# A change to a kernel

A Trainium2 kernel in Tile for eight cores. Each change is traced through the code before it is run; then its result is given, and at the end why.

## The inputs

From the reference program:

~~~python
D_MODEL = 1024
BATCH = 1
SEQ = 1024
DEPTH = 1
CTX_LEN = 256
GRID_W = 64
POOL_WIDTH = D_MODEL
POOL_GROUPS = 4
POOL_GROUP_DIM = POOL_WIDTH // POOL_GROUPS
POOL_WINDOWS = (2, 4, 8, 16)
N_HEADS = 16
QK_NOPE = 128
QK_ROPE = 64
V_DIM = 128
Q_LORA = 256
KV_LORA = 128
MLA_WIDTH = N_HEADS * V_DIM
ROPE_THETA = 10000.0
Q_BLOCK = 128
NORM_EPS = 1e-6
IN_SPLITS = (POOL_WIDTH, POOL_WIDTH, Q_LORA, KV_LORA + QK_ROPE, MLA_WIDTH, D_MODEL, D_MODEL)
IN_WIDTH = sum(IN_SPLITS)
kernel_name = "hybrid_pool_mla_prefix_dit_block"
_drawn_inputs = setup_float32
def setup_float32(seed: int = 0) -> dict:
    key = jax.random.key(0)
    ks = jax.random.split(key, 20)
    f32 = jnp.float32
    n = lambda k, shape, s: jax.random.normal(k, shape, f32) * s
    return {
        "x": n(ks[0], (BATCH, SEQ, D_MODEL), 1.0),
        "c": n(ks[1], (BATCH, D_MODEL), 1.0),
        "ctx": n(ks[2], (BATCH, CTX_LEN, D_MODEL), 1.0),
        "c_ctx": n(ks[3], (D_MODEL,), 1.0),
        "ada_w": n(ks[4], (DEPTH, D_MODEL, 3 * D_MODEL), D_MODEL ** -0.5),
        "ada_b": n(ks[5], (DEPTH, 3 * D_MODEL), 0.02),
        "norm_g": 1.0 + n(ks[6], (DEPTH, D_MODEL), 0.05),
        "w_in": n(ks[7], (DEPTH, D_MODEL, IN_WIDTH), D_MODEL ** -0.5),
        "b_gate": n(ks[8], (DEPTH, 2 * D_MODEL), 0.02),
        "w_pool": n(ks[9], (DEPTH, POOL_GROUPS, POOL_GROUP_DIM, POOL_GROUP_DIM), POOL_GROUP_DIM ** -0.5),
        "pool_scale": 1.0 + n(ks[10], (DEPTH, POOL_WIDTH), 0.1),
        "q_norm_g": 1.0 + n(ks[11], (DEPTH, Q_LORA), 0.05),
        "w_qb": n(ks[12], (DEPTH, Q_LORA, N_HEADS * (QK_NOPE + QK_ROPE)), Q_LORA ** -0.5),
        "kv_norm_g": 1.0 + n(ks[13], (DEPTH, KV_LORA), 0.05),
        "w_kvb": n(ks[14], (DEPTH, KV_LORA, N_HEADS * (QK_NOPE + V_DIM)), KV_LORA ** -0.5),
        "w_proj_pool": n(ks[15], (DEPTH, POOL_WIDTH, D_MODEL), POOL_WIDTH ** -0.5),
        "w_proj_mla": n(ks[16], (DEPTH, MLA_WIDTH, D_MODEL), MLA_WIDTH ** -0.5),
        "w_out": n(ks[17], (DEPTH, D_MODEL, D_MODEL), D_MODEL ** -0.5),
        "final_g": 1.0 + n(ks[18], (D_MODEL,), 0.05),
    }
def setup_float32(seed=0):
    import zlib
    import numpy as np
    out = dict(_drawn_inputs(seed))
    spreads = {}
    factors = {'ctx': 8.0,
     'ada_b': 4.093,
     'norm_g': 2.679,
     'b_gate': 8.0,
     'q_norm_g': 8.0,
     'kv_norm_g': 8.0}
    for name, (base, spread) in spreads.items():
        noise = np.random.default_rng([zlib.crc32(name.encode()), seed]).standard_normal(out[name].shape)
        drawn = base * np.exp(spread * noise) if base else spread * noise
        out[name] = __import__('jax').numpy.asarray(drawn.astype(out[name].dtype))
    for name, factor in factors.items():
        out[name] = (out[name] * factor).astype(out[name].dtype)
    return out
def setup_inputs():
    return {k: jnp.asarray(v).astype(jnp.bfloat16) for k, v in setup_float32(0).items()}
~~~

## The kernel

This version passes the check below. Parts that the changes do not touch are left out, as marked.

~~~python
import contextlib
import numpy as np
from concourse import mybir
import concourse.bass as bass
from concourse.libnrt import PhysicalAddress
from concourse.masks import make_identity
from concourse.replica_groups import get_dma_mask_from_physical, logical_to_physical_core_id
F32 = mybir.dt.float32
BF = mybir.dt.bfloat16
F16 = mybir.dt.float16
AF = mybir.ActivationFunctionType
ALU = mybir.AluOpType
AX = mybir.AxisListType
GROUPS = [list(range(8))]
SYNC = (mybir.DependencyClass.Sync, mybir.DependencyReason.DATA)
def input_shard_spec():
    cores = ("core_a", "core_b", "hbm")
    return {
        "ctx": (None, cores, None),
        "ada_w": (None, None, cores),
        "ada_b": (None, cores),
    }
def _tables():
    grid_w, half = 64, 32
    t_row = np.repeat(np.arange(16, dtype=np.float32), grid_w)
    t_col = np.tile(np.arange(grid_w, dtype=np.float32), 16)
# ... lines 27 to 31 left out
    tab = np.zeros((8, 128, 1040), np.float16)
# ... lines 33 to 55 left out
def kernel(tc, ins, outs):
    with contextlib.ExitStack() as es:
        E = mybir.EngineType
        es.enter_context(tc.manual_schedule(engines={E.PE, E.DVE, E.Activation, E.SP, E.Pool}))
        _body(tc, ins, outs, es)
def _body(tc, ins, outs, es):
# ... lines 62 to 67 left out
    wp = es.enter_context(tc.sbuf_pool(name="wp", bufs=6))
    at = es.enter_context(tc.sbuf_pool(name="at", bufs=2))
    a1 = es.enter_context(tc.sbuf_pool(name="a1", bufs=1))
    psr = es.enter_context(tc.psum_pool(name="psr", bufs=1))
    es0 = contextlib.ExitStack()
    ps0 = es0.enter_context(tc.psum_pool(name="ps0", bufs=5))
    def s_tile(shape, dt, name):
        return ps0.tile(shape, dt, name=name, tag="s")
    vec = sb.tile([16, 128], BF, name="vec")
    vec1 = sb.tile([11, 128], BF, name="vec1")
    vec2 = sb.tile([11, 128], BF, name="vec2")
    def rows(ap):
        return ap.rearrange("(k p) -> k p", p=128)
    nc.sync.dma_start(out=vec[0:8, :], in_=rows(ins["c"][0]))
    nc.scalar.dma_start(out=vec[8:16, :], in_=rows(ins["c_ctx"]))
    ada = wp.tile([128, 8, 384], BF, name="ada", tag="wch")
# ... lines 84 to 86 left out
    xh = sb.tile([48, 1024], BF, name="xh")
    nc.scalar.dma_start(out=xh[0:32, :], in_=ins["ctx"][0])
    pid = nc.sync.partition_id()
    xo = sb.tile([128, 1024], BF, name="xo")
# ... lines 91 to 94 left out
    wqkv = wp.tile([128, 8, 448], BF, name="wqkv", tag="wch")
    nc.sync.dma_start(out=wqkv[:, 0:4, :], in_=w_in[:, 0:4, 2048:2496])
    idb = sb.tile([128, 128], BF, name="idb")
    make_identity(nc, idb[:])
    mhalf = sb.tile([128, 4], F32, name="mhalf")
    nc.gpsimd.memset(mhalf[:], -0.5)
    warm = sb.tile([128, 1], F32, name="warm")
# ... lines 102 to 104 left out
    idh = sb.tile([128, 128], F16, name="idh")
    nc.vector.tensor_copy(idh[:], idb[:])
    st = sb.tile([128, 8], F32, name="st")
    nc.vector.memset(st[:], 1.0)
    s3 = sb.tile([128, 4], F32, name="s3")
    nc.vector.memset(s3[:], 1.0)
    ones_b = sb.tile([128, 128], BF, name="ones_b")
    nc.vector.memset(ones_b[:], 1.0)
    ones_h = sb.tile([128, 128], F16, name="ones_h")
# ... lines 114 to 117 left out
    qrp = sb.tile([128, 16, 128], F16, name="qrp")
    cka = sb.tile([128, 10, 129], F16, name="cka")
    nc.gpsimd.memset(qrp[:], 0.0)
    nc.gpsimd.memset(cka[:, :, 128:129], 1.0)
    def dummies(n):
        pdm = psr.tile([128, 384], F32, name="pdm", tag="f")
        for _ in range(n):
            nc.tensor.matmul(pdm[:], lhsT=ones_b[:], rhs=ada[:, 0, :], start=True, stop=True, skip_group_check=True)
    pv = s_tile([128, 16], BF, "pv")
    nc.tensor.transpose(pv[:], vec[:], idb[0:16, 0:16])
    vc = sb.tile([128, 16], F32, name="vc")
    nc.vector.tensor_copy(vc[:], pv[:])
    th = sb.tile([128, 16], F32, name="th")
    nc.scalar.activation(th[:], vc[:], AF.Tanh, scale=0.5)
    nc.vector.tensor_scalar(th[:], th[:], 0.5, 0.5, ALU.mult, ALU.add)
    sc = sb.tile([128, 2, 8], F16, name="sc")
# ... lines 134 to 136 left out
    vc1 = sb.tile([128, 11], F32, name="vc1")
# ... lines 138 to 144 left out
    adm = sb.tile([128, 3, 2], F32, name="adm")
# ... lines 146 to 148 left out
    vc2 = sb.tile([128, 11], F32, name="vc2")
    ps_half = sb.tile([128, 8], F32, name="ps_half")
    dummies(7)
    junk = sb.tile([128, 1024], BF, name="junk")
    junk2 = sb.tile([48, 1024], BF, name="junk2")
    nc.scalar.activation(junk[:], xo[:], AF.Square, scale=1.0 / 32, accum_out=st[:, 0:1])
    adg = sb.tile([128, 8, 6], F32, name="adg")
# ... lines 156 to 165 left out
    dgx = sb.tile([128, 128], F16, name="dgx")
    nc.vector.tensor_scalar(dgx[:], idh[:], st[:, 2:3], None, ALU.mult)
    dgh = sb.tile([48, 48], F16, name="dgh")
# ... lines 169 to 172 left out
    for ks in ((0, 1, 2), (3, 4, 5, 6), (7,)):
        t = s_tile([128, len(ks), 128], F32, "pxo") if len(ks) > 1 else psr.tile([128, 1, 128], F32, name="pxo7", tag="sm")
# ... lines 175 to 180 left out
    def held(dma, src):
        tc.add_manual_dep(dma.ins, src.ins.name, mybir.DependencyInfo(*SYNC), reason="exchange goes first")
    held(nc.sync.dma_start(out=wqkv[:, 4:8, :], in_=w_in[:, 4:8, 2048:2496]), adm_i)
    tab = sb.tile([128, 1040], F16, name="tab")
    nc.sync.dma_start(out=tab[:], in_=d_tab[bass.ds(pid, 1)].rearrange("r p t -> (r p) t"))
    wqbt, wkvt = [], []
    for g in range(4):
        t = sb.tile([128, 2, 768], BF, name=f"wqb{g}")
        wqbt.append(t)
        t = sb.tile([128, 1024], BF, name=f"wkv{g}")
        wkvt.append(t)
    def load_g(g):
        d1 = nc.sync.dma_start(out=wqbt[g][:], in_=w_qb[:, :, g * 768:(g + 1) * 768])
        d2 = nc.sync.dma_start(out=wkvt[g][:], in_=ins["w_kvb"][0][:, g * 1024:(g + 1) * 1024])
        return [d1, d2]
    load_g(0)
    load_g(1)
    W = {}
    def load_w(nm, col, k0, dst=None, after=None, ah=0):
        t = dst if dst is not None else wp.tile([128, 8, 512], BF, name="wch", tag="wch")
        src = ins[nm][0].rearrange("(k p) c -> p k c", p=128)[:, k0:k0 + 8, col:col + 512]
        for hh in range(2):
            d = nc.sync.dma_start(out=t[:, hh * 4:(hh + 1) * 4, :], in_=src[:, hh * 4:(hh + 1) * 4, :])
            if after is not None and hh == ah:
                held(d, after)
        W[(nm, col, k0)] = t
    qan = sb.tile([128, 256], F16, name="qan")
    qaT = sb.tile([128, 2, 128], F16, name="qaT")
    qnT = sb.tile([128, 16, 128], F16, name="qnT", tag="A")
    qtT = sb.tile([128, 16, 128], F16, name="qtT")
    wkT = sb.tile([128, 16, 128], BF, name="wkT", tag="G")
    wqr = sb.tile([128, 2, 16, 64], BF, name="wqr", tag="B")
    qraw = sb.tile([128, 8, 128], F16, name="qraw", tag="D")
    rtmp = sb.tile([128, 8, 128], F16, name="rtmp", tag="E")
    ctmp = sb.tile([128, 8, 128], F16, name="ctmp", tag="F")
    bg = sb.tile([16, 128], BF, name="bg")
    bgT = sb.tile([128, 16], F32, name="bgT")
    fg = sb.tile([1, 1024], BF, name="fg")
    rot_t = tab[:, 384:512]
    def q0(g):
        hs = slice(g * 4, g * 4 + 4)
        for k in range(2):
            nc.gpsimd.tensor_copy(wqr[:, k, hs], wqbt[g][:, k, :].rearrange("p (h c) -> p h c", c=192)[:, :, 128:192])
    def qA(g, alloc, copy):
        pw = alloc([128, 4, 128], BF, "pw")
        for j in range(4):
            nc.tensor.transpose(pw[:, j, :], wkvt[g][:, j * 256:j * 256 + 128], idb[:])
        copy(wkT[:, g * 4:g * 4 + 4, :], pw[:])
    def qB(g, alloc, copy):
        pn = alloc([128, 4, 128], F32, "pn")
        for j in range(4):
            for k in range(2):
                nc.tensor.matmul(pn[:, j, :], lhsT=wqbt[g][:, k, j * 192:j * 192 + 128], rhs=qaT[:, k, :],
                                 start=(k == 0), stop=(k == 1))
        copy(qnT[:, g * 4:g * 4 + 4, :], pn[:])
    def qC(g, alloc):
        pr = alloc([128, 2, 128], F32, "pr")
        for j in range(2):
            for k in range(2):
                nc.tensor.matmul(pr[:, j, :], lhsT=wqr[:, k, g * 4 + 2 * j:g * 4 + 2 * j + 2, :].rearrange("p a c -> p (a c)"),
                                 rhs=qaT[:, k, :], start=(k == 0), stop=(k == 1))
        nc.scalar.copy(qraw[:, g * 2:g * 2 + 2, :], pr[:])
    def qD(g, alloc):
        pt = alloc([128, 4, 128], F32, "pt")
        for j in range(4):
            h = g * 4 + j
            nc.tensor.matmul(pt[:, j, :], lhsT=wkT[:, h, :], rhs=qnT[:, h, :], start=True, stop=True)
        nc.scalar.copy(qtT[:, g * 4:g * 4 + 4, :], pt[:])
    def qE_mm(g, alloc):
        gs = slice(g * 2, g * 2 + 2)
        prr = alloc([128, 2, 128], F32, "prr")
        nc.tensor.matmul(prr[:], lhsT=rot_t, rhs=qraw[:, gs, :], start=True, stop=True)
        return prr
    def qE_ev(g, prr, eng):
        gs = slice(g * 2, g * 2 + 2)
        cosb = tab[:, 128:256].unsqueeze(1).to_broadcast([128, 2, 128])
        sinb = tab[:, 256:384].unsqueeze(1).to_broadcast([128, 2, 128])
        eng.tensor_tensor(ctmp[:, gs, :], qraw[:, gs, :], cosb, ALU.mult)
        nc.vector.tensor_tensor(rtmp[:, gs, :], prr[:], sinb, ALU.mult)
        qv = qrp[:].rearrange("p (a two) t -> p a two t", two=2)
        eng.tensor_tensor(qv[0:64, gs, 0, :], ctmp[0:64, gs, :], rtmp[0:64, gs, :], ALU.add)
        eng.tensor_tensor(qv[64:128, gs, 1, :], ctmp[64:128, gs, :], rtmp[64:128, gs, :], ALU.add)
    def qE(g, alloc, eng):
        qE_ev(g, qE_mm(g, alloc), eng)
    kall = sb.tile([128, 8, 320], F16, name="kall")
    with tc.collective(replica_groups=GROUPS, shared_outs=[kall[:]], sems=1) as cc:
        AB = sb.tile([128, 2, 8, 2], F32, name="AB")
        nc.vector.scalar_tensor_tensor(AB[:, 0], av[:, 8:16, :], 1.0,
                                       vc1[:, 0:8].unsqueeze(2).to_broadcast([128, 8, 2]), ALU.add, ALU.mult)
        nc.vector.tensor_copy(AB[:, 1], av[:, 0:8, :])
        hx = sb.tile([128, 8, 176], F16, name="hx")
        for k in range(3):
            nc.vector.tensor_scalar(hx[:, k, 8:136], pxo[k], AB[:, 0, k, 0:1], AB[:, 1, k, 0:1], ALU.mult, ALU.add)
        for k in range(3, 8):
            nc.scalar.activation(hx[:, k, 8:136], pxo[k], AF.Identity, bias=AB[:, 1, k, 0:1], scale=AB[:, 0, k, 0:1])
        tmpc = sb.tile([128, 8, 48], F32, name="tmpc")
        nc.vector.tensor_tensor(tmpc[:, :, 0:32], pxh[:, :, 0:32], AB[:, 0, :, 1:2].to_broadcast([128, 8, 32]), ALU.mult)
        nc.vector.tensor_tensor(hx[:, :, 144:176], tmpc[:, :, 0:32], AB[:, 1, :, 1:2].to_broadcast([128, 8, 32]), ALU.add)
        pq = s_tile([128, 192], F32, "pq")
        for n, k in enumerate((0, 3, 1, 4, 2, 5, 6, 7)):
            nc.tensor.matmul(pq[:], lhsT=hx[:, k, 8:136], rhs=wqkv[:, k, 256:448], start=(n == 0), stop=(n == 7))
        pc = s_tile([32, 192], F32, "pc")
# ... lines 283 to 287 left out
        pay = sb.tile([128, 256], F16, name="pay")
        payc = sb.tile([32, 256], F16, name="payc")
        krr = sb.tile([128, 64], F32, name="krr")
        r3 = sb.tile([128, 3], F32, name="r3")
        nc.scalar.activation(junk[:, 0:128], pq[:, 0:128], AF.Square, scale=128 ** -0.5, accum_out=s3[:, 0:1])
        nc.vector.tensor_copy(krr[:], pq[:, 128:192])
        t1 = sb.tile([128, 64], F32, name="t1")
        t2 = sb.tile([128, 64], F32, name="t2")
        kv4 = krr[:].rearrange("p (s h j) -> p s h j", s=2, h=2)
        sn4 = tab[:, 64:128].rearrange("p (s h j) -> p s h j", s=2, h=2)
        t24 = t2[:].rearrange("p (s h j) -> p s h j", s=2, h=2)
        nc.vector.tensor_tensor(t1[:], krr[:], tab[:, 0:64], ALU.mult)
        nc.vector.tensor_scalar(s3[:, 0:1], s3[:, 0:1], 1e-6, None, ALU.add)
        nc.gpsimd.tensor_tensor(r3[:, 0:1], s3[:, 0:1], mhalf[:, 0:1], ALU.pow)
        nc.vector.tensor_tensor(t24[:, :, 0, :], kv4[:, :, 1, :], sn4[:, :, 0, :], ALU.mult)
        nc.vector.tensor_tensor(t24[:, :, 1, :], kv4[:, :, 0, :], sn4[:, :, 1, :], ALU.mult)
        nc.vector.tensor_tensor(pay[:, 128:192], t1[:], t2[:], ALU.add)
        nc.vector.tensor_copy(pay[:, 0:128], pq[:, 0:128])
        nc.scalar.activation(junk[0:32, 0:128], pc[:, 0:128], AF.Square, scale=128 ** -0.5, accum_out=s3[0:32, 1:2])
        nc.vector.tensor_scalar(s3[:, 1:2], s3[:, 1:2], 1e-6, None, ALU.add)
        nc.gpsimd.tensor_tensor(r3[:, 1:2], s3[:, 1:2], mhalf[:, 0:1], ALU.pow)
        nc.vector.tensor_copy(pay[:, 192:256], pay[:, 128:192])
        nc.scalar.copy(payc[:, 0:192], pc[:])
        nc.scalar.copy(payc[:, 192:256], payc[:, 128:192])
        nc.scalar.activation(junk[:, 0:256], pqq[:], AF.Square, scale=1.0 / 16, accum_out=s3[:, 2:3])
        dgk = sb.tile([128, 128], F16, name="dgk")
        nc.vector.tensor_scalar(dgk[:], idh[:], r3[:, 0:1], None, ALU.mult)
        nc.vector.tensor_scalar(s3[:, 2:3], s3[:, 2:3], 1e-6, None, ALU.add)
        nc.gpsimd.tensor_tensor(r3[:, 2:3], s3[:, 2:3], mhalf[:, 0:1], ALU.pow)
        dgc = sb.tile([32, 32], F16, name="dgc")
        nc.vector.tensor_scalar(dgc[:], idh[0:32, 0:32], r3[0:32, 1:2], None, ALU.mult)
        ppr = s_tile([128, 160], F32, "ppr")
        ppt = s_tile([128, 160], F32, "ppt")
# ... lines 321 to 324 left out
        mine = sb.tile([128, 2, 160], F16, name="mine")
# ... lines 326 to 334 left out
        dgq = sb.tile([128, 128], F16, name="dgq")
# ... lines 336 to 340 left out
        for j in range(2):
            nc.vector.tensor_scalar(qaT[:, j, :], pqa[:, j, :], vc2[:, j:j + 1], None, ALU.mult)
        qA(1, s_tile, nc.vector.tensor_copy)
        qB(0, s_tile, nc.scalar.copy)
        qC(0, s_tile)
        qB(1, s_tile, nc.vector.tensor_copy)
# ... lines 347 to 349 left out
        qD(1, s_tile)
        qE(1, s_tile, nc.gpsimd)
        cc.wait_inc(cc.sems[0], inc, acquire=[kall[:]])
    mb = tab[:, 1024:1040].unsqueeze(1).to_broadcast([128, 8, 16])
    nc.vector.tensor_tensor(tmpc[:, :, 32:48], pxh[:, :, 32:48], AB[:, 0, :, 0:1].to_broadcast([128, 8, 16]), ALU.mult)
    nc.gpsimd.tensor_tensor(tmpc[:, :, 32:48], tmpc[:, :, 32:48], AB[:, 1, :, 0:1].to_broadcast([128, 8, 16]), ALU.add)
    nc.gpsimd.tensor_tensor(hx[:, :, 0:8], tmpc[:, :, 32:40], mb[:, :, 0:8], ALU.mult)
    nc.gpsimd.tensor_tensor(hx[:, :, 136:144], tmpc[:, :, 40:48], mb[:, :, 8:16], ALU.mult)
    load_w("w_in", 2496, 0, after=mine_i, ah=1)
    load_g(2)
# ... lines 360 to 365 left out
    wpool = sb.tile([128, 4, 2, 256], BF, name="wpool")
    nc.sync.dma_start(out=wpool[:], in_=ins["w_pool"][0].rearrange("g (k p) d -> p g k d", p=128))
    load_w("w_in", 1536, 0)
    wo = [sb.tile([128, 8, 512], BF, name=f"wo{i}") for i in range(2)]
# ... lines 370 to 379 left out
    kcx = sb.tile([128, 2, 2, 128], F16, name="kcx")
    kal4 = kall[:].rearrange("p r (a t) -> p a r t", a=2)
    for a in range(2):
        nc.scalar.copy(kcx[:, a].rearrange("p b t -> p (b t)").rearrange("p (r t) -> p r t", t=32),
                       kal4[:, a, :, 128:160])
    def key(a, kt):
        return kall[:, kt, a * 160:a * 160 + 128] if kt < 8 else kcx[:, a, kt - 8, :]
    es0.close()
    psS = es.enter_context(tc.psum_pool(name="psS", bufs=1, reuse_waits="tile"))
    S = psS.tile([128, 2, 10, 128], F32, name="S")
    Sbank = S[:].rearrange("p a k q -> p (a k q)")
    zT = sb.tile([128, 16, 128], BF, name="zT")
    gm2 = sb.tile([128, 16, 128], BF, name="gm2")
    gp2 = sb.tile([128, 8, 128], BF, name="gp2")
    H = {}
    def scores(h):
        for kt in (range(10) if h % 2 == 0 else (2, 3, 4, 5, 6, 7, 8, 9, 0, 1)):
            shared = (kt >= 8) if h % 2 == 0 else (kt < 2)
            for a, q in enumerate((qtT, qrp)):
                m = nc.tensor.matmul(S[:, h % 2, kt, :], lhsT=key(a, kt), rhs=q[:, h, :], start=(a == 0), stop=(a == 1), skip_group_check=True)
                if h and not shared:
                    for d in (H[h - 1]["dmax"], H[h - 1]["dsub"]):
                        tc.declare_no_dep(m.ins, d.ins, reason="other banks")
    def d_max(h):
        mx = at.tile([128, 128], BF, name="mx", tag="mx")
        d = nc.vector.tensor_reduce(mx[:], S[:, h % 2].rearrange("p k q -> p q k"), axis=AX.X, op=ALU.max)
        H[h] = dict(mx=mx, dmax=d)
        return d
    def p_maxT(h):
        pm = psr.tile([128, 128], BF, name="pm", tag="sm")
        nc.tensor.transpose(pm[:], H[h]["mx"][:], idb[:])
        H[h]["pm"] = pm
    def d_maxT(h):
        pm = H[h]["pm"]
        nm = at.tile([128, 1], F32, name="nm", tag="nm")
        nc.vector.reduce_max(nm[:], pm[:], axis=AX.X)
        D = at.tile([128, 128], BF, name="D", tag="D")
        nc.vector.tensor_scalar(D[:], idb[:], nm[:], None, ALU.mult)
        H[h]["D"] = D
    def p_bcast(h):
        pb = psr.tile([128, 128], F32, name="pb", tag="sm")
        nc.tensor.matmul(pb[:], lhsT=ones_b[:], rhs=H[h]["D"][:], start=True, stop=True)
        mbc = at.tile([128, 128], F32, name="mbc", tag="mbc")
        nc.scalar.copy(mbc[:], pb[:])
        H[h]["mbc"] = mbc
    def d_sub(h):
        sx = at.tile([128, 10, 128], F32, name="sx", tag="sx")
        H[h]["dsub"] = nc.vector.tensor_tensor(sx[:], S[:, h % 2], H[h]["mbc"][:].unsqueeze(1).to_broadcast([128, 10, 128]), ALU.subtract)
        H[h]["sx"] = sx
        return H[h]["dsub"]
    def a_exp(h):
        P = at.tile([128, 10, 128], BF, name="P", tag="P")
        nc.scalar.activation(P[:], H[h]["sx"][:], AF.Exp, scale=192 ** -0.5)
        H[h]["P"] = P
    def p_pv(h):
        po = psr.tile([128, 129], F32, name="po", tag="po")
        for kt in range(10):
            nc.tensor.matmul(po[:], lhsT=H[h]["P"][:, kt, :], rhs=cka[:, kt, :], start=(kt == 0), stop=(kt == 9))
        H[h]["po"] = po
    def d_rcp(h):
        ri = at.tile([128, 1], F32, name="ri", tag="ri")
        nc.vector.reciprocal(ri[:], H[h]["po"][:, 128:129])
        H[h]["ri"] = ri
    def a_oc(h):
        ri = H[h]["ri"]
        oc = at.tile([128, 128], F16, name="oc", tag="oc")
        nc.scalar.activation(oc[:], H[h]["po"][:, 0:128], AF.Copy, scale=ri[:])
        H[h]["oc"] = oc
    def p_oT(h):
        poT = psr.tile([128, 128], F16, name="poT", tag="sm")
        nc.tensor.transpose(poT[:], H[h]["oc"][:], idh[:])
        H[h]["poT"] = poT
    def a_oT(h):
        poT = H[h]["poT"]
        ocT = at.tile([128, 128], F16, name="ocT", tag="ocT")
        nc.scalar.copy(ocT[:], poT[:])
        H[h]["ocT"] = ocT
    def p_wv(h):
        pz = psr.tile([128, 128], F32, name="pz", tag="sm")
        g, j = h // 4, h % 4
        nc.tensor.matmul(pz[:], lhsT=wkvt[g][:, j * 256 + 128:j * 256 + 256], rhs=H[h]["ocT"][:], start=True, stop=True)
        H[h]["pz"] = pz
    def d_z(h):
        nc.vector.scalar_tensor_tensor(zT[:, h, :], H[h]["pz"][:], 0.5, gm2[:, h, :], ALU.mult, ALU.mult)
    def f_alloc(shape, dt, name):
        return psr.tile(shape, dt, name=name, tag="f")
    def f_gate(dst, base, g):
        w = W[("w_in", base, 0)]
        box = {}
        def mm(j, k):
            def go():
                if not box:
                    box["p"] = f_alloc([128, 4, 128], F32, "pg")
                nc.tensor.matmul(box["p"][:, j, :], lhsT=w[:, k, j * 128:(j + 1) * 128], rhs=hx[:, k, 8:136],
                                 start=(k == 0), stop=(k == 7))
            return go
        def evac():
            tg = at.tile([128, 4, 128], F16, name="tg", tag="tg")
            xg = at.tile([128, 4, 128], F16, name="xg", tag="xg")
            nc.scalar.activation(tg[:], box["p"][:], AF.Tanh, scale=0.5)
            nc.scalar.copy(xg[:], box["p"][:])
            nc.gpsimd.tensor_tensor(tg[:], tg[:], xg[:], ALU.mult)
            nc.gpsimd.tensor_tensor(dst[:, g * 4:(g + 1) * 4, :], tg[:], xg[:], ALU.add)
        return [mm(j, k) for j in range(4) for k in range(8)], evac
    uT = sb.tile([128, 8, 144], F32, name="uT")
    dT = sb.tile([128, 8, 128], F16, name="dT")
    zpT = sb.tile([128, 8, 128], BF, name="zpT")
    def pool_part(g):
        src = uT[:, 2 * g:2 * g + 2, :]
        width = 144
        for lv in range(g + 1):
            step = 1 << lv
            dst = a1.tile([128, 2, 144], F32, name=f"pl{lv % 2}", tag=f"pl{lv % 2}")
            width -= step
            nc.gpsimd.tensor_tensor(dst[:, :, 0:width], src[:, :, 0:width], src[:, :, step:step + width], ALU.add)
            src = dst
        o = 8 - (1 << g)
        m = a1.tile([128, 2, 128], F32, name="plm", tag="plm")
        cb = tab[:, 512 + g * 128:640 + g * 128].unsqueeze(1).to_broadcast([128, 2, 128])
        nc.gpsimd.tensor_tensor(m[:], src[:, :, o:o + 128], cb, ALU.mult)
        nc.gpsimd.tensor_tensor(dT[:, 2 * g:2 * g + 2, :], m[:], uT[:, 2 * g:2 * g + 2, 8:136], ALU.subtract)
    def f_u(tiles):
        box = {}
        def mm(n, ct, k):
            def go():
                if not box:
                    box["p"] = f_alloc([128, len(tiles), 144], F32, "pu")
                w = W[("w_in", 512 * (ct // 4), 0)]
                c0 = (ct % 4) * 128
                nc.tensor.matmul(box["p"][:, n, :], lhsT=w[:, k, c0:c0 + 128], rhs=hx[:, k, 0:144],
                                 start=(k == 0), stop=(k == 7))
            return go
        def evac():
            nc.scalar.copy(uT[:, tiles[0]:tiles[-1] + 1, :], box["p"][:])
            for g in range(4):
                if 2 * g + 1 in tiles:
                    pool_part(g)
        return [mm(n, ct, k) for n, ct in enumerate(tiles) for k in range(8)], evac
    def f_pool(hf):
        box = {}
        def mm(j, k):
            def go():
                if not box:
                    box["p"] = psr.tile([128, 4, 128], F32, name="pp", tag="po")
                g, e = (hf * 4 + j) // 2, j % 2
                nc.tensor.matmul(box["p"][:, j, :], lhsT=wpool[:, g, k, e * 128:(e + 1) * 128], rhs=dT[:, 2 * g + k, :],
                                 start=(k == 0), stop=(k == 1))
            return go
        def evac():
            for j in range(4):
                ct = hf * 4 + j
                nc.vector.scalar_tensor_tensor(zpT[:, ct, :], box["p"][:, j, :], ps_half[:, ct:ct + 1], gp2[:, ct, :], ALU.mult, ALU.mult)
        return [mm(j, k) for j in range(4) for k in range(2)], evac
    late = {}
    def lazy(name, shape, dt, tag):
        if name not in late:
            late[name] = sb.tile(shape, dt, name=name, tag=tag)
        return late[name]
    def f_m(i):
        w = W[("w_in", 4544 + 512 * i, 0)]
        box = {}
        def mm(j, k):
            def go():
                if not box:
                    box["p"] = f_alloc([128, 4, 128], F32, "pmg")
                nc.tensor.matmul(box["p"][:, j, :], lhsT=w[:, k, j * 128:(j + 1) * 128], rhs=hx[:, k, 8:136], start=(k == 0), stop=(k == 7))
            return go
        def evac():
            thm = lazy("thm", [128, 4, 512], F16, "A")
            for j in range(4):
                nc.scalar.activation(thm[:, i, j * 128:(j + 1) * 128], box["p"][:, j, :], AF.Tanh, scale=0.5, bias=bgT[:, i * 4 + j:i * 4 + j + 1])
        return [mm(j, k) for j in range(4) for k in range(8)], evac
    def f_pp(i):
        w = W[("w_proj_pool", 512 * i, 0)]
        box = {}
        def mm(j, k):
            def go():
                if not box:
                    box["p"] = f_alloc([128, 4, 128], F32, "py")
                nc.tensor.matmul(box["p"][:, j, :], lhsT=w[:, k, j * 128:(j + 1) * 128], rhs=zpT[:, k, :], start=(k == 0), stop=(k == 7))
            return go
        def evac():
            mgp = lazy("mgp", [128, 2, 512], BF, "B")
            nc.vector.scalar_tensor_tensor(mgp[:, i, :], late["thm"][:, i, :], 1.0, box["p"][:].rearrange("p a t -> p (a t)"), ALU.add, ALU.mult)
        return [mm(j, k) for j in range(4) for k in range(8)], evac
    gbc = sb.tile([128, 1024], F32, name="gbc")
    fgb = sb.tile([128, 1024], BF, name="fgb")
    Dgs = []
    for hf in range(2):
        Dg = a1.tile([128, 4, 128], F16, name=f"Dg{hf}")
        for j in range(4):
            nc.gpsimd.tensor_scalar(Dg[:, j, :], idh[:], av[:, 16 + hf * 4 + j, 0:1], 0.5, ALU.mult, ALU.mult)
        Dgs.append(Dg)
    def po_alloc(shape, dt, name):
        return psr.tile(shape, dt, name=name, tag="po")
    def f_rows(hf):
        box = {}
        Dg = Dgs[hf]
        def go():
            box["p"] = po_alloc([128, 512], F32, "pgb")
            nc.tensor.matmul(box["p"][:], lhsT=ones_h[:], rhs=Dg[:].rearrange("p a b -> p (a b)"), start=True, stop=True)
        def evac():
            nc.scalar.copy(gbc[:, hf * 512:(hf + 1) * 512], box["p"][:])
        return [go], evac
    def f_fg(hf):
        box = {}
        def go():
            box["p"] = po_alloc([128, 512], F32, "pfg")
            nc.tensor.matmul(box["p"][:], lhsT=ones_b[0:1, :], rhs=fg[:, hf * 512:(hf + 1) * 512], start=True, stop=True)
        def evac():
            nc.scalar.copy(fgb[:, hf * 512:(hf + 1) * 512], box["p"][:])
        return [go], evac
    def qp(fn, g, *a):
        return [lambda: fn(g, po_alloc, *a)], None
    def qe(g):
        box = {}
        def go():
            box["p"] = qE_mm(g, po_alloc)
        return [go], lambda: qE_ev(g, box["p"], nc.gpsimd)
    fillers = {
        0: [f_gate(gm2, 2496, 0)],
        1: [f_gate(gm2, 3008, 1), qp(qA, 2, nc.scalar.copy)],
        2: [f_u([0, 1, 2]), qp(qB, 2, nc.scalar.copy)],
        3: [f_u([3, 4, 5]), qp(qC, 2)],
        4: [f_u([6, 7]), qp(qD, 2)],
        5: [f_gate(gm2, 3520, 2), qe(2)],
        6: [f_gate(gp2, 1024, 0), qp(qA, 3, nc.scalar.copy)],
        7: [f_gate(gp2, 1536, 1), qp(qB, 3, nc.scalar.copy)],
        8: [f_gate(gm2, 4032, 3), qp(qC, 3)],
        9: [f_m(0), qp(qD, 3)],
# ... lines 610 to 615 left out
    def fgroup(s, i):
        fs = fillers.get(s, [])
        return fs[i] if i < len(fs) else ([], None)
    pm_ins = []
    def pm_mm(hs):
        for h in hs:
            for j in range(8):
                w = W[("w_proj_mla", 512 * (j // 4), 8 * (h // 8))]
                m = nc.tensor.matmul(Sbank[:, j * 128:(j + 1) * 128], lhsT=w[:, h % 8, (j % 4) * 128:(j % 4 + 1) * 128],
                                     rhs=zT[:, h, :], start=(h == 0 and j % 4 == 0), stop=(h == 15), skip_group_check=True)
                pm_ins.append(m)
                for d in ("dmax", "dsub"):
                    if d in H.get(15, {}):
                        tc.declare_no_dep(m.ins, H[15][d].ins, reason="other banks")
    def keys_rows():
        for g in range(2):
            pk = psr.tile([128, 5, 128], F16, name="pk", tag=("po", "sm")[g])
            for j in range(5):
                nc.tensor.transpose(pk[:, j, :], key(0, g * 5 + j), idh[:])
            nc.scalar.copy(cka[:, g * 5:(g + 1) * 5, 0:128], pk[:])
    pend = []
    for s in range(0, 16):
        scores(s)
        for ev in pend:
            ev()
        if 2 <= s:
            p_oT(s - 2)
        if 1 <= s:
            a_exp(s - 1)
        if 2 <= s:
            a_oT(s - 2)
        if s == 0:
            keys_rows()
        mm0, ev0 = fgroup(s, 0)
        mm1, ev1 = fgroup(s, 1)
        na = 8 if s == 0 else (len(mm0) * 10) // 16
        for f in mm0[:na]:
            f()
        if s == 15:
            pm_mm(range(0, 3))
        d = d_max(s)
        if s == 15:
            for m in pm_ins:
                tc.declare_no_dep(d.ins, m.ins, reason="other banks")
        if 1 <= s:
            p_pv(s - 1)
            d_rcp(s - 1)
            a_oc(s - 1)
        p_maxT(s)
        d_maxT(s)
        if s:
            for f in mm0[na:]:
                f()
        if s == 15:
            pm_mm((3,))
        p_bcast(s)
        if s == 0:
            f, ev = f_rows(0)
            f[0]()
            ev()
            for f in mm0[na:]:
                f()
            f, ev = f_rows(1)
            f[0]()
            ev()
        if s == 1:
            pbg = psr.tile([128, 16], BF, name="pbg", tag="po")
            nc.tensor.transpose(pbg[:], bg[:], idb[0:16, 0:16])
            nc.vector.tensor_scalar(bgT[:], pbg[:], 0.5, None, ALU.mult)
        if s == 15:
            pm_mm(range(4, 7))
        for f in mm1:
            f()
        if 2 <= s:
            p_wv(s - 2)
        if s == 5:
            q0(3)
        if s == 1:
            q0(2)
        d = d_sub(s)
        if s == 15:
            for m in pm_ins:
                tc.declare_no_dep(d.ins, m.ins, reason="other banks")
        if 2 <= s:
            d_z(s - 2)
        if s in (9, 10, 11, 12):
            i, kk = (s - 9) // 2, ((s - 9) % 2) * 4
            nc.gpsimd.tensor_tensor(wo[i][:, kk:kk + 4, :], wo[i][:, kk:kk + 4, :],
                                    gbc[:, i * 512:(i + 1) * 512].unsqueeze(1).to_broadcast([128, 4, 512]), ALU.mult)
        pend = [ev for ev in (ev0, ev1) if ev is not None]
    fall = [wp.tile([128, 8, 512], BF, name="fall", tag="wch") for _ in range(2)]
    for f in fall:
        nc.gpsimd.memset(f[:], 0.0)
    a_exp(15)
    p_oT(14)
    a_oT(14)
    pm_mm(range(7, 10))
    p_pv(15)
    p_wv(14)
    d_rcp(15)
    a_oc(15)
    d_z(14)
    pm_mm(range(10, 13))
    p_oT(15)
    a_oT(15)
    pm_mm((13,))
    p_wv(15)
    d_z(15)
    pm_mm((14,))
    mgT = sb.tile([128, 8, 128], BF, name="mgT", tag="E")
    thm, mgp = late["thm"], late["mgp"]
    pm_mm((15,))
    sf = sb.tile([128, 4], F32, name="sf")
    py2 = []
    for i in range(2):
        t = psr.tile([128, 512], F32, name="pw2", tag=("po", "f")[i])
        nc.tensor.matmul(t[:], lhsT=idb[:], rhs=xo[:, i * 512:(i + 1) * 512], start=True, stop=False)
        py2.append(t)
    pdm = psr.tile([128, 512], F32, name="pdm", tag="sm")
    for i in range(2):
        tm = a1.tile([128, 512], BF, name=f"tm{i}")
        nc.vector.scalar_tensor_tensor(tm[:], thm[:, 2 + i, :], 1.0, Sbank[:, i * 512:(i + 1) * 512], ALU.add, ALU.mult)
        nc.vector.tensor_tensor(mgT[:, i * 4:(i + 1) * 4, :].rearrange("p a t -> p (a t)"), tm[:], mgp[:, i, :], ALU.add)
    for n in range(4):
        nc.tensor.matmul(pdm[:], lhsT=idb[:], rhs=xo[:, 0:512], start=True, stop=True, skip_group_check=True)
    for k0 in (0, 4):
        for i in range(2):
            for k in range(k0, k0 + 4):
                nc.tensor.matmul(py2[i][:], lhsT=mgT[:, k, :], rhs=wo[i][:, k, :], start=False, stop=(k == 7))
    for i in range(2):
        nc.scalar.activation(junk[:, i * 512:(i + 1) * 512], py2[i][:], AF.Square, scale=1.0 / 32, accum_out=sf[:, i:i + 1])
    nc.vector.scalar_tensor_tensor(sf[:, 2:3], sf[:, 0:1], 1e-6, sf[:, 1:2], ALU.add, ALU.add)
    nc.gpsimd.tensor_tensor(sf[:, 3:4], sf[:, 2:3], mhalf[:, 0:1], ALU.pow)
    fin = sb.tile([128, 1024], BF, name="fin", tag="F")
    with tc.collective(replica_groups=GROUPS, shared_outs=[f[:] for f in fall], sems=2) as cc:
        for i in range(2):
            sl = slice(i * 512, (i + 1) * 512)
            nc.vector.scalar_tensor_tensor(fin[:, sl], py2[i][:], sf[:, 3:4], fgb[:, sl], ALU.mult, ALU.mult)
        for arm in tc.SwitchCoreId([mybir.EngineType.Pool], n=128):
            rank = arm.logical % 8
            first = arm.logical - rank
            phys = [logical_to_physical_core_id(first + r) for r in range(8)]
            masks = [get_dma_mask_from_physical(p, phys[0]) if p != phys[0] else 0xFFFF for p in phys]
            to = PhysicalAddress.from_phys(phys[0])
            for i in range(2):
# ... lines 761 to 768 left out
~~~

## The check

Each version is built for the chip and then run in the instruction-level simulator with its race detector on. The run must end, and the outputs must be finite and agree with the reference within bounds. A version can fail by a data race, a semaphore race, a deadlock, NaN or inf, wrong values, a read of memory that it has not written, or a refusal by the build. The simulator fills memory that was never written with NaN and refuses most reads of bytes that still belong to an earlier tile. Tile gives a tile its slot at its first write; tiles of one tag take their slots in the order in which the code first writes them, while other ready work may be reordered; a deadlock over slots is found when the kernel is built.

## Change 1, to the kernel above

~~~diff
--- before.py
+++ after.py
@@ -260,6 +260,16 @@
         qv = qrp[:].rearrange("p (a two) t -> p a two t", two=2)
         eng.tensor_tensor(qv[0:64, gs, 0, :], ctmp[0:64, gs, :], rtmp[0:64, gs, :], ALU.add)
         eng.tensor_tensor(qv[64:128, gs, 1, :], ctmp[64:128, gs, :], rtmp[64:128, gs, :], ALU.add)
+    def qE_act(g, prr):
+        gs = slice(g * 2, g * 2 + 2)
+        nc.scalar.copy(rtmp[:, gs, :], prr[:])
+        cosb = tab[:, 128:256].unsqueeze(1).to_broadcast([128, 2, 128])
+        sinb = tab[:, 256:384].unsqueeze(1).to_broadcast([128, 2, 128])
+        nc.gpsimd.tensor_tensor(ctmp[:, gs, :], qraw[:, gs, :], cosb, ALU.mult)
+        nc.gpsimd.tensor_tensor(rtmp[:, gs, :], rtmp[:, gs, :], sinb, ALU.mult)
+        qv = qrp[:].rearrange("p (a two) t -> p a two t", two=2)
+        nc.gpsimd.tensor_tensor(qv[0:64, gs, 0, :], ctmp[0:64, gs, :], rtmp[0:64, gs, :], ALU.add)
+        nc.gpsimd.tensor_tensor(qv[64:128, gs, 1, :], ctmp[64:128, gs, :], rtmp[64:128, gs, :], ALU.add)
     def qE(g, alloc, eng):
         qE_ev(g, qE_mm(g, alloc), eng)
     kall = sb.tile([128, 8, 320], F16, name="kall")
@@ -397,9 +407,9 @@
             shared = (kt >= 8) if h % 2 == 0 else (kt < 2)
             for a, q in enumerate((qtT, qrp)):
                 m = nc.tensor.matmul(S[:, h % 2, kt, :], lhsT=key(a, kt), rhs=q[:, h, :], start=(a == 0), stop=(a == 1), skip_group_check=True)
-                if h and not shared:
-                    for d in (H[h - 1]["dmax"], H[h - 1]["dsub"]):
-                        tc.declare_no_dep(m.ins, d.ins, reason="other banks")
+                if h:
+                    for n in (("dsub1",) if shared else ("dmax", "dsub0", "dsub1")):
+                        tc.declare_no_dep(m.ins, H[h - 1][n].ins, reason="other banks")
     def d_max(h):
         mx = at.tile([128, 128], BF, name="mx", tag="mx")
         d = nc.vector.tensor_reduce(mx[:], S[:, h % 2].rearrange("p k q -> p q k"), axis=AX.X, op=ALU.max)
@@ -421,12 +431,18 @@
         nc.tensor.matmul(pb[:], lhsT=ones_b[:], rhs=H[h]["D"][:], start=True, stop=True)
         mbc = at.tile([128, 128], F32, name="mbc", tag="mbc")
         nc.scalar.copy(mbc[:], pb[:])
-        H[h]["mbc"] = mbc
+        H[h]["pb"] = mbc
     def d_sub(h):
         sx = at.tile([128, 10, 128], F32, name="sx", tag="sx")
-        H[h]["dsub"] = nc.vector.tensor_tensor(sx[:], S[:, h % 2], H[h]["mbc"][:].unsqueeze(1).to_broadcast([128, 10, 128]), ALU.subtract)
+        parts = (slice(8, 10), slice(0, 8)) if h % 2 == 0 else (slice(0, 2), slice(2, 10))
+        for n, b in enumerate(parts):
+            nb = b.stop - b.start
+            d = nc.vector.tensor_tensor(sx[:, b, :], S[:, h % 2, b, :], H[h]["pb"][:].unsqueeze(1).to_broadcast([128, nb, 128]), ALU.subtract)
+            H[h][f"dsub{n}"] = d
+            if h == 15:
+                for m in pm_ins:
+                    tc.declare_no_dep(d.ins, m.ins, reason="other banks")
         H[h]["sx"] = sx
-        return H[h]["dsub"]
     def a_exp(h):
         P = at.tile([128, 10, 128], BF, name="P", tag="P")
         nc.scalar.activation(P[:], H[h]["sx"][:], AF.Exp, scale=192 ** -0.5)
@@ -446,7 +462,7 @@
         nc.scalar.activation(oc[:], H[h]["po"][:, 0:128], AF.Copy, scale=ri[:])
         H[h]["oc"] = oc
     def p_oT(h):
-        poT = psr.tile([128, 128], F16, name="poT", tag="sm")
+        poT = psr.tile([128, 128], F16, name="poT", tag="po")
         nc.tensor.transpose(poT[:], H[h]["oc"][:], idh[:])
         H[h]["poT"] = poT
     def a_oT(h):
@@ -455,7 +471,7 @@
         nc.scalar.copy(ocT[:], poT[:])
         H[h]["ocT"] = ocT
     def p_wv(h):
-        pz = psr.tile([128, 128], F32, name="pz", tag="sm")
+        pz = psr.tile([128, 128], F32, name="pz", tag="po")
         g, j = h // 4, h % 4
         nc.tensor.matmul(pz[:], lhsT=wkvt[g][:, j * 256 + 128:j * 256 + 256], rhs=H[h]["ocT"][:], start=True, stop=True)
         H[h]["pz"] = pz
@@ -520,15 +536,17 @@
         def mm(j, k):
             def go():
                 if not box:
-                    box["p"] = psr.tile([128, 4, 128], F32, name="pp", tag="po")
+                    box["p"] = psr.tile([128, 4, 128], F32, name="pp", tag="sm")
                 g, e = (hf * 4 + j) // 2, j % 2
                 nc.tensor.matmul(box["p"][:, j, :], lhsT=wpool[:, g, k, e * 128:(e + 1) * 128], rhs=dT[:, 2 * g + k, :],
                                  start=(k == 0), stop=(k == 1))
             return go
         def evac():
+            tp = a1.tile([128, 4, 128], F32, name="tp", tag="tp")
             for j in range(4):
                 ct = hf * 4 + j
-                nc.vector.scalar_tensor_tensor(zpT[:, ct, :], box["p"][:, j, :], ps_half[:, ct:ct + 1], gp2[:, ct, :], ALU.mult, ALU.mult)
+                nc.scalar.activation(tp[:, j, :], box["p"][:, j, :], AF.Copy, scale=ps_half[:, ct:ct + 1])
+            nc.gpsimd.tensor_tensor(zpT[:, hf * 4:hf * 4 + 4, :], tp[:], gp2[:, hf * 4:hf * 4 + 4, :], ALU.mult)
         return [mm(j, k) for j in range(4) for k in range(2)], evac
     late = {}
     def lazy(name, shape, dt, tag):
@@ -572,6 +590,8 @@
         Dgs.append(Dg)
     def po_alloc(shape, dt, name):
         return psr.tile(shape, dt, name=name, tag="po")
+    def sm_alloc(shape, dt, name):
+        return psr.tile(shape, dt, name=name, tag="sm")
     def f_rows(hf):
         box = {}
         Dg = Dgs[hf]
@@ -584,18 +604,15 @@
     def f_fg(hf):
         box = {}
         def go():
-            box["p"] = po_alloc([128, 512], F32, "pfg")
+            box["p"] = sm_alloc([128, 512], F32, "pfg")
             nc.tensor.matmul(box["p"][:], lhsT=ones_b[0:1, :], rhs=fg[:, hf * 512:(hf + 1) * 512], start=True, stop=True)
         def evac():
             nc.scalar.copy(fgb[:, hf * 512:(hf + 1) * 512], box["p"][:])
         return [go], evac
     def qp(fn, g, *a):
-        return [lambda: fn(g, po_alloc, *a)], None
+        return [lambda: fn(g, sm_alloc, *a)], None
     def qe(g):
-        box = {}
-        def go():
-            box["p"] = qE_mm(g, po_alloc)
-        return [go], lambda: qE_ev(g, box["p"], nc.gpsimd)
+        return [lambda: qE_act(g, qE_mm(g, sm_alloc))], None
     fillers = {
         0: [f_gate(gm2, 2496, 0)],
         1: [f_gate(gm2, 3008, 1), qp(qA, 2, nc.scalar.copy)],
@@ -624,7 +641,7 @@
                 m = nc.tensor.matmul(Sbank[:, j * 128:(j + 1) * 128], lhsT=w[:, h % 8, (j % 4) * 128:(j % 4 + 1) * 128],
                                      rhs=zT[:, h, :], start=(h == 0 and j % 4 == 0), stop=(h == 15), skip_group_check=True)
                 pm_ins.append(m)
-                for d in ("dmax", "dsub"):
+                for d in ("dmax", "dsub0", "dsub1"):
                     if d in H.get(15, {}):
                         tc.declare_no_dep(m.ins, H[15][d].ins, reason="other banks")
     def keys_rows():
@@ -633,95 +650,93 @@
             for j in range(5):
                 nc.tensor.transpose(pk[:, j, :], key(0, g * 5 + j), idh[:])
             nc.scalar.copy(cka[:, g * 5:(g + 1) * 5, 0:128], pk[:])
-    pend = []
+    pend = None
     for s in range(0, 16):
         scores(s)
-        for ev in pend:
-            ev()
-        if 2 <= s:
-            p_oT(s - 2)
-        if 1 <= s:
-            a_exp(s - 1)
-        if 2 <= s:
-            a_oT(s - 2)
         if s == 0:
             keys_rows()
         mm0, ev0 = fgroup(s, 0)
         mm1, ev1 = fgroup(s, 1)
-        na = 8 if s == 0 else (len(mm0) * 10) // 16
+        if 2 <= s:
+            p_wv(s - 2)
+        for f in mm1:
+            f()
+        if pend is not None:
+            pend()
+        if 1 <= s:
+            a_exp(s - 1)
+        if ev1 is not None:
+            ev1()
+        na = 8 if s == 0 else 26 - 2 * len(mm1) if s < 2 else 26 - max(1, len(mm1))
+        na = min(na, len(mm0) * 5 // 6)
+        na = min(na, 18)
+        nb = min(na + 3, len(mm0))
         for f in mm0[:na]:
             f()
         if s == 15:
-            pm_mm(range(0, 3))
+            pm_mm((0, 1))
         d = d_max(s)
-        if s == 15:
-            for m in pm_ins:
-                tc.declare_no_dep(d.ins, m.ins, reason="other banks")
-        if 1 <= s:
-            p_pv(s - 1)
-            d_rcp(s - 1)
-            a_oc(s - 1)
-        p_maxT(s)
-        d_maxT(s)
-        if s:
-            for f in mm0[na:]:
-                f()
-        if s == 15:
-            pm_mm((3,))
-        p_bcast(s)
-        if s == 0:
-            f, ev = f_rows(0)
-            f[0]()
-            ev()
-            for f in mm0[na:]:
-                f()
-            f, ev = f_rows(1)
-            f[0]()
-            ev()
-        if s == 1:
-            pbg = psr.tile([128, 16], BF, name="pbg", tag="po")
-            nc.tensor.transpose(pbg[:], bg[:], idb[0:16, 0:16])
-            nc.vector.tensor_scalar(bgT[:], pbg[:], 0.5, None, ALU.mult)
-        if s == 15:
-            pm_mm(range(4, 7))
-        for f in mm1:
-            f()
-        if 2 <= s:
-            p_wv(s - 2)
-        if s == 5:
-            q0(3)
-        if s == 1:
-            q0(2)
-        d = d_sub(s)
         if s == 15:
             for m in pm_ins:
                 tc.declare_no_dep(d.ins, m.ins, reason="other banks")
         if 2 <= s:
             d_z(s - 2)
+        p_maxT(s)
+        d_maxT(s)
+        for f in mm0[na:nb]:
+            f()
+        if 1 <= s:
+            p_pv(s - 1)
+            d_rcp(s - 1)
+        p_bcast(s)
+        if 1 <= s:
+            a_oc(s - 1)
+        if s == 0:
+            f, ev = f_rows(0)
+            f[0]()
+            ev()
+        for f in mm0[nb:]:
+            f()
+        if s == 0:
+            f, ev = f_rows(1)
+            f[0]()
+            ev()
+            pbg = psr.tile([128, 16], BF, name="pbg", tag="po")
+            nc.tensor.transpose(pbg[:], bg[:], idb[0:16, 0:16])
+            nc.vector.tensor_scalar(bgT[:], pbg[:], 0.5, None, ALU.mult)
+        d_sub(s)
+        if s == 15:
+            pm_mm((2,))
+        if 1 <= s:
+            p_oT(s - 1)
+            a_oT(s - 1)
+        if s == 5:
+            q0(3)
+        if s == 1:
+            q0(2)
         if s in (9, 10, 11, 12):
             i, kk = (s - 9) // 2, ((s - 9) % 2) * 4
             nc.gpsimd.tensor_tensor(wo[i][:, kk:kk + 4, :], wo[i][:, kk:kk + 4, :],
                                     gbc[:, i * 512:(i + 1) * 512].unsqueeze(1).to_broadcast([128, 4, 512]), ALU.mult)
-        pend = [ev for ev in (ev0, ev1) if ev is not None]
+        pend = ev0
     fall = [wp.tile([128, 8, 512], BF, name="fall", tag="wch") for _ in range(2)]
     for f in fall:
         nc.gpsimd.memset(f[:], 0.0)
     a_exp(15)
-    p_oT(14)
-    a_oT(14)
-    pm_mm(range(7, 10))
+    pm_mm((3, 4))
+    p_wv(14)
+    d_z(14)
+    pm_mm((5, 6, 7))
     p_pv(15)
-    p_wv(14)
     d_rcp(15)
     a_oc(15)
-    d_z(14)
-    pm_mm(range(10, 13))
+    pm_mm((8, 9))
     p_oT(15)
     a_oT(15)
-    pm_mm((13,))
+    pm_mm((10, 11))
     p_wv(15)
     d_z(15)
-    pm_mm((14,))
+    pm_mm((12, 13, 14))
     mgT = sb.tile([128, 8, 128], BF, name="mgT", tag="E")
     thm, mgp = late["thm"], late["mgp"]
     pm_mm((15,))
~~~

### Trace

1. Hunks in order.
 - `qE_act` added: ACT copy of `prr` into `rtmp`, then four Pool ops on `ctmp`, `rtmp`, `qrp`.
 - `scores`: new no-dependency list over `dmax`, `dsub0`, `dsub1`.
 - `p_bcast` stores `mbc` under key "pb"; `d_sub` becomes two subtracts, bank 2 first.
 - `poT` and `pz` move from tag sm to po.
 - `f_pool` moves from po to sm; its evacuation uses a new F32 tile `tp` (2048 B a partition), ACT and Pool.
 - `sm_alloc` added; `pfg`, `qp` and `qe` use it.
 - `pm_mm` names both subtracts.
 - Main loop and tail reordered; `pend` is one evacuation, `ev1()` runs in its own step; `pbg` moves from s=1 to s=0.

2. Banks of S. `S` is [128, 2, 10, 128] F32, 5120 B per half, 2048 B per bank, so four kt per bank. Half 0: kt 0-3 bank 0, 4-7 bank 1, 8-9 bank 2. Half 1: kt 0-1 bank 2, 2-5 bank 3, 6-9 bank 4. For even h `parts` gives 8:10 (bank 2) and 0:8 (banks 0, 1); for odd h 0:2 (bank 2) and 2:10 (banks 3, 4).

3. Can a matmul meet a DVE read in one bank with no edge? Take h=1. Kt 2-9 write banks 3, 4 and drop edges to `dmax`, `dsub0`, `dsub1` of head 0, which read banks 0-2. Kt 0, 1 write bank 2 and drop only `dsub1`, in banks 0, 1; `dmax` and `dsub0` stay. For h=2, kt 0-7 write banks 0, 1 against head 1 in 2-4; kt 8, 9 keep `dsub0` of head 1. h=15 repeats h=1. Edges to head h-2, which read the same half, are never dropped. The Trainium skill (PSUM page) puts a collision at bank × quadrant, and every dropped pair is in different banks.

4. Do the start flags harm each other in bank 2? Each kt pair is a=0 with start, then a=1, adjacent on PE, whose matmuls complete in program order; a later start clears bits, not finished data. This holds.

5. `pm_mm` writes `Sbank` columns 0-1023, banks 0 and 1. At s=15 head 15 reads banks 2-4, so dropping both subtracts and `dmax` is sound. `pm_mm((0, 1))` precedes `d_max(15)`; `H.get(15, {})` is then empty, and the loop after `d_max` covers those instructions. The loop inside `d_sub` covers both parts. `dsub1` of head 14 reads banks 0, 1 and its edge is kept. Start occurs at h=0, j=0 and j=4, once per bank; scores(15) is wholly issued before. Head sets: 0,1; 2; 3,4; 5,6,7; 8,9; 10,11; 12,13,14; 15, each once. `d_z(14)` precedes 14 and `d_z(15)` precedes 15.

6. Tag po, one slot. s=0: `pk`, `pgb`, `pgb`, `pbg`, each evacuated directly. s=1: `po`(0), read by `d_rcp(0)` and `a_oc(0)`, then `poT`(0), read by `a_oT(0)`. s=2: `pz`(0), read by `d_z(0)` after `d_max(2)`; only then `p_pv(1)` opens `po`(1); then `poT`(1). s=15 follows the same order. Tail: `pz`(14), `d_z(14)`, `po`(15), `poT`(15), `pz`(15), `d_z(15)`, `pw2`. No tile is opened before the last reader of its predecessor is written.

7. Tag sm. s=0: `pk`, `pm`, `pb`. s=1: `pw` from `qA(2)`, copied inside, then `pm`, `pb`. s=5: `prr`, copied by ACT at once. Does `f_pool` or `f_fg` hold sm across `p_maxT`? As group 1, `ev1()` closes it before `p_maxT(s)`. The later entries of `fillers` are left out. In the passing code an `f_pool` in group 0 would open po with mm0[:5] before `p_pv` and be evacuated next step, blocking that slot, so it had to be group 1. `f_fg` has one call, so that argument does not reach it. Its place is not printed, and the verdict does not rest on a guess.

8. Tag f: `pend()` evacuates the preceding gate or u tile before mm0 opens the next. s=1: na = 24, then 18, nb = 21, remainder 11. s=2: 24 calls, na = 18, nb = 21. s=15 needs a group 0 of its own only if unseen entries give one; `pend` of s=15 was dropped in the old loop too, so no evacuated result can be expected there.

9. Cross-engine cycle? In step s, DVE runs `d_max(s)`, `d_z(s-2)`, `d_maxT(s)`, `d_rcp(s-1)`, subtracts. PE runs scores, `p_wv(s-2)`, fillers, `p_maxT`, `p_pv(s-1)`, `p_bcast`, `p_oT(s-1)`. `p_pv` needs `P` (ACT, earlier) and `d_z(s-2)`, which needs the earlier `p_wv`. `p_bcast` needs `D`, before `d_rcp` on DVE. ACT copies `mbc` before `a_oc`, and `d_sub` needs only `mbc`. Each wait points backwards.

10. Operands and names. "pb" is set in `p_bcast` before `d_sub` reads it; no printed reader of "mbc" or "dsub" remains. The subtract takes one PSUM and one SBUF input. `qE_act` gives Pool only SBUF tiles; `prr` is read by ACT. In `f_pool`, ACT reads PSUM with a [128, 1] scale, Pool multiplies `tp` by `gp2`. `gp2`'s second half is evacuated in `pend()` at s=8, before any `ev1` of s=8 or later. `rtmp` becomes F16 before the sine.

11. Data timing of q parts: `qC(2)` at s=3 writes `qraw` before `qE` at s=5; scores(8) comes later. `qnT` is last read by `qD(3)` at s=9, while `thm` (tag "A") is first written at s=10. `ctmp`, `rtmp` have their writes edged per tile; Pool-to-Pool order through SBUF comes from generated semaphores.

12. `pbg` one step earlier: is `bg` loaded by then? The tile dependency makes PE wait. A cycle could form if the `bg` DMA stood behind a "wch" load that waits for readers of step 1. That DMA line is left out; nothing printed puts it there.

13. Space: printed SBUF tiles come to 204404 B before padding, plus `tp` 2048 gives 206452 B, against about 208 KiB usable. That leaves about 6 KiB.

14. Weighing: the riskiest new access is the head h matmul into bank 2 while the second subtract of h-1 may still run. `parts` closes it, since `dsub0` alone covers bank 2 and its edge stays. What remains open is the unseen `bg` load and filler entries. The forecast is a pass.

Verdict before the run: it passes the check (chance of passing: 84 in 100).

### Result

The version passed the check.

## Why change 1 passed

A near version deadlocked:

~~~text
concourse.bass_interp.DeadlockException: Deadlock detected!
Tile py_2019 (needed by I-2020, InstMatmult from kernel.py::577) is waiting for a slot of tag 'f' of pool 'psr' (bufs=1); all of that tag's slots are held by py_1924.
Tile fall_2174 (needed by I-2176, InstMemset from kernel.py::727) is waiting for a slot of tag 'wch' of pool 'wp' (bufs=6); all of that tag's slots are held by fall_2173, wch_500, wch_503, wch_506, wch_509, wch_512.
If the tiles on a line above must be live at the same time, raise bufs= for their tag or give some of them another tag.
[cut]
~~~

From that version to this one:

~~~diff
--- before.py
+++ after.py
@@ -662,6 +662,5 @@
         for f in mm1:
             f()
-        dve_pend = 13 < s
-        if pend is not None and not dve_pend:
+        if pend is not None:
             pend()
         if 1 <= s:
@@ -690,6 +689,4 @@
             p_pv(s - 1)
             d_rcp(s - 1)
-        if pend is not None and dve_pend:
-            pend()
         p_bcast(s)
         if 1 <= s:
~~~

Tag `f` of `psr` has one slot (`bufs=1`). Each group-0 gate, u, m or pp tile takes it at its first `mm0` matmul and frees it only after its evacuation, held in `pend` until the next step. The new loop keeps this legal by placing `if pend is not None:` / `pend()` before `for f in mm0[:na]:`, so the old tile's last reader is written before the next tile's first write.

The near version set `dve_pend = 13 < s` and, at s=14 and 15, ran `pend()` only after `mm0[:na]`, `mm0[na:nb]`, `p_pv` and `d_rcp`. Its message says `py_2019` waits for tag `f`, held by `py_1924`: the second `f_pp` tile opened before the first one's reader, which stood later in the code. The step is likely 14; those `fillers` entries are left out. The `wch` line, where `fall_2174` finds six slots held, is likely a consequence, since the stalled PE work still needs those weights.

The deciding rule, slots given at first write and in code order within a tag, comes from the stated Tile behaviour, and `manual_schedule` holds each engine to the written order; the message confirms the holder.

The other delicate place is S: `parts` puts the bank-2 subtract first as `dsub0`, whose edge the bank-2 matmuls keep. That guard removed: not run.

On a chip. No chip run of this version is shown, and a pass in the simulator leaves that open.

The trace in hindsight. The forecast was right. Step 8 decided it: it names tag f and says `pend()` evacuates the preceding tile before mm0 opens the next, exactly the order the near version broke. Steps 3 to 5 closed the bank edges correctly, and step 13's 204404 B and 206452 B recount exactly.

Step 9's DVE list does not name the `f_pp` evacuation, the one the near version moved.

Steps 7, 8 and 12 rested on left-out lines: the later `fillers` entries and the `bg` load. The pass settles that neither deadlocks in this build, and that the tiles still fit beside `tp`.

To carry over. When a software-pipelined loop under `manual_schedule` is reordered and a PSUM tag has one slot, check for every step that the deferred evacuation of the old tile is written before the first matmul that opens the next tile of that tag.
